# A change to a kernel

A Trainium2 kernel in raw Bass. Each change is traced through the code before it is run; then its result is given, and at the end why.

## The inputs

From the reference program:

~~~python
D_MODEL = 2048
BATCH = 1
SEQ = 256
DEPTH = 1
MIX_WIDTH = D_MODEL
ATTN_WIDTH = MIX_WIDTH // 2
LRU_WIDTH = MIX_WIDTH - ATTN_WIDTH
HEAD_DIM = 64
N_Q_HEADS = ATTN_WIDTH // HEAD_DIM
N_KV_HEADS = 4
Q_PER_KV = N_Q_HEADS // N_KV_HEADS
WINDOW = 128
BLOCK = 128
ROPE_THETA = 10000.0
LRU_BLOCK = 64
N_LRU_BLOCKS = LRU_WIDTH // LRU_BLOCK
CONV_WIDTH = 4
CONV_PAD_LEFT = 2
CONV_PAD_RIGHT = CONV_WIDTH - 1 - CONV_PAD_LEFT
LRU_C = 8.0
PEER_HEADS = 8
PEER_QDIM = 256
PEER_HALF = PEER_QDIM // 2
N_KEYS = 128
N_EXPERTS = N_KEYS * N_KEYS
PEER_TOPK = 16
PEER_CHUNK = 128
EPS = 1e-6
NEG = -1e30
Q_COLS = N_Q_HEADS * HEAD_DIM
KV_COLS = N_KV_HEADS * HEAD_DIM
IN_COLS = Q_COLS + 2 * KV_COLS + 2 * LRU_WIDTH
DEPTH_2 = 2
N_A_LAYERS = DEPTH_2 // 2
N_B_LAYERS = DEPTH_2 - N_A_LAYERS
SSD_EXPAND = 2
SSD_D_INNER = SSD_EXPAND * D_MODEL
SSD_HEAD_DIM = 64
SSD_N_HEADS = SSD_D_INNER // SSD_HEAD_DIM
SSD_N_GROUPS = 8
SSD_HEADS_PER_GROUP = SSD_N_HEADS // SSD_N_GROUPS
def setup_inputs(seed=0):
    out = dict(first_inputs(seed))
    for name, value in second_inputs(seed + 1).items():
        if name != "x":
            out[name + "_2"] = value
    return out
def setup_inputs(seed=0):
    import zlib
    import numpy as np
    out = dict(_drawn_inputs(seed))
    spreads = {}
    factors = {'sink': 8.0,
     'fwd_ba': 8.0,
     'fwd_bx': 8.0,
     'bwd_ba': 8.0,
     'bwd_bx': 8.0,
     'g_attn_out': 4.927,
     'g_lru_out': 5.356,
     'g_ffn': 8.0,
     'ada_b_2': 6.647,
     'ln_g_2': 3.938,
     'ln_b_2': 4.016,
     'a_conv_b_2': 8.0,
     'a_D_2': 8.0,
     'a_norm_g_2': 8.0}
    for name, (base, spread) in spreads.items():
        noise = np.random.default_rng([zlib.crc32(name.encode()), seed]).standard_normal(out[name].shape)
        drawn = base * np.exp(spread * noise) if base else spread * noise
        out[name] = __import__('jax').numpy.asarray(drawn.astype(out[name].dtype))
    for name, factor in factors.items():
        out[name] = (out[name] * factor).astype(out[name].dtype)
    return out
~~~

## The kernel

This version passes the check below. Parts that the changes do not touch are left out, as marked.

~~~python
from contextlib import ExitStack
import numpy as np
import concourse.bass as bass
from concourse import mybir
ALU = mybir.AluOpType
ACT = mybir.ActivationFunctionType
AX = mybir.AxisListType
F32 = mybir.dt.float32
F32R = mybir.dt.float32r
BF16 = mybir.dt.bfloat16
U32 = mybir.dt.uint32
ds = bass.ds
P = 128
S = 256
TT = S // P
# ... lines 16 to 86 left out
class Chain:
    def __init__(self, eng, sem):
        self.eng, self.sem, self.n = eng, sem, 0
        self.offset = None
    def __call__(self, instruction):
        self.post(instruction)
        self.wait()
    def post(self, instruction):
        instruction.then_inc(self.sem, 1)
        self.n += 1
    def wait(self, back=0):
        n = self.n - back
        self.eng.wait_ge(self.sem, n if self.offset is None else self.offset + n)
    def loop(self, j, per):
        self.start, self.per = self.n, per
        self.offset = j * per
    def end(self, trips):
        assert self.n - self.start == self.per, (self.n - self.start, self.per)
        self.n = self.start + self.per * trips
        self.offset = None
def build(nc, a, out):
    ctx = ExitStack()
    with ctx:
# ... lines 110 to 114 left out
        def sem(name):
            if name not in names:
                names[name] = ctx.enter_context(nc.semaphore(name))
            return names[name]
# ... lines 119 to 164 left out
        qn = sb("qn", [P, TT, QC], F32, mixer)
# ... lines 166 to 190 left out
        slots = sb("slots", [P, 3, TT * PH, TOPK], F32, route)
        rsum = sb("rsum", [P, TT * PH], F32, route)
        route.close()
        experts = ExitStack()
        hid1 = sb("hid1", [P, EB, S], F32, experts)
        hid = [hid0, hid1]
        hot1 = sb("hot1", [P, 2, 4, NK, 2], BF16, experts)
        iota2 = sb("iota2", [P, NK, 2], BF16, experts)
        hot2 = sb("hot2", [P, 2, 4, EB, 2], BF16, experts)
        hot2_gate = sb("hot2_gate", [P, 2, 3, 4, EB, 2], BF16, experts)
        ada = sb("ada", [P, 3, ADA], F32, experts)
        acc_up = sb("acc_up", [P, 2, ADA], F32, experts)
        acc_down = sb("acc_down", [P, 3, ADA], F32, experts)
        st2_hi = sb("st2_hi", [P, 2, S], F32R, experts)
        st2_lo = sb("st2_lo", [P, 2, S], F32R, experts)
        experts.close()
        final = ExitStack()
        row = sb("row", [P, D], F32, final)
        final.close()
        peer.close()
        ssd = ExitStack()
        xbc = sb("xbc", [P, BC, S], F32, ssd)
        spreading = ExitStack()
        gate_diag = sb("gate_diag", [P, 2, D], F32R, spreading)
        ada_a = sb("ada_a", [P, 3, ADA], F32, spreading)
        ada_acc_a = sb("ada_acc_a", [P, 3, ADA], F32, spreading)
        spreading.close()
        cbuf = sb("cbuf", [P, 2, S], F32, ssd)
        w_dt = sb("w_dt", [P, KC, SHEADS], F32, ssd)
        causal = sb("causal", [P, P], F32, ssd)
        causal_b = sb("causal_b", [P, P], BF16, ssd)
        ident_b = sb("ident_b", [P, P], BF16, ssd)
        dts = sb("dts", [SHEADS, 3, S], F32, ssd)
        step = ExitStack()
        dtt = sb("dtt", [SHEADS, 5, S], F32, step)
        step.close()
        decay_part = sb("decay_part", [SHEADS, 2, S + P], F32R, ssd)
        zt = sb("zt", [P, 2, S], F32, ssd)
        dtn = sb("dtn", [P, TT, SHEADS], F32, ssd)
        nacn = sb("nacn", [P, TT, SHEADS], F32, ssd)
        xs_st = sb("xs_st", [P, 4, S], F32, ssd)
        b_st = sb("b_st", [P, S], F32, ssd)
        pick_h = sb("pick_h", [SHEADS, 8, P], F32R, ssd)
        xd = sb("xd", [P, TT, 512], F32, ssd)
        cbm = sb("cbm", [P, 384], F32, ssd)
        ex = sb("ex", [P, 2, 384], F32, ssd)
        roots = ExitStack()
        rg = sb("rg", [P, SG * S], F32, roots)
        roots.close()
        ada_z = sb("ada_z", [P, 3, ADA], F32, ssd)
        ada_acc_z = sb("ada_acc_z", [P, 3, ADA], F32, ssd)
        mm_ = sb("mm_", [P, 2, 384], F32, ssd)
        sq = [xs_st[:, :, :], xd[:, :, :].rearrange("p t n -> p (t n)").rearrange("p (c s) -> p c s", s=S)]
        ssd.close()
        norms = ExitStack()
        Y = sb("Y", [P, TT, D], F32, norms)
        rows = sb("rows", [P, 2, D], F32, norms)
        norms.close()
        dil = ExitStack()
        k2T = sb("k2T", [P, DG * DH, S], F32, dil)
        v2n = sb("v2n", [P, TT, DG * DH * P], F32, dil)
        q2T = sb("q2T", [P, DG * DH, S], F32, dil)
        zn = sb("zn", [P, TT, DH * P], F32, dil)
        cd = sb("cd", [P, CD.n], F32, dil)
        q_st = sb("q_st", [P, DG, S], F32, dil)
        sc2 = sb("sc2", [P, 2, 9 * P], F32, dil)
        sm2 = sb("sm2", [P, 2, 8], F32, dil)
        dil.close()
        oT = k2T
        early = q2T[:, :, :].rearrange("p c s -> p (c s)")
        ada_k = early[:, 0:3 * ADA].rearrange("p (q n) -> p q n", n=ADA)
        ada_acc_k = early[:, 3 * ADA:6 * ADA].rearrange("p (q n) -> p q n", n=ADA)
        raw_loaded = [sem(f"raw_loaded{u}") for u in range(4)]
        hi_done, lo_done, tile_used = sem("hi_done"), sem("lo_done"), sem("tile_used")
        stage_hi_done, stage_lo_done = sem("stage_hi_done"), sem("stage_lo_done")
        consts_loaded, x_loaded, params_loaded = sem("consts_loaded"), sem("x_loaded"), sem("params_loaded")
        xt_turned, xt_hi_done, xt_lo_done = sem("xt_turned"), sem("xt_hi_done"), sem("xt_lo_done")
        act_free, dve_free = sem("act_free"), sem("dve_free")
        ACT_BLOCKS = {"gate": 0, "w_pq": 8, "up0": 24, "up1": 56, "up2": 88, "up3": 120, "z": 152, "k2": 184, "q2": 208}
        DVE_BLOCKS = {"rec": 0, "xbc": 8}
# ... lines 271 to 277 stand in the diff
        def st(first, second, s):
            return (first if s < 2 else second)[:, s % 2, :]
        def rotate(eng, link, tt, src, heads, outs):
            x = src.rearrange("p (h d) -> p h d", d=HD)
            n = heads * 32
            flat = rtmp[:, :, :].rearrange("p a s -> p (a s)")
            tmp = [flat[:, i * n:(i + 1) * n].rearrange("p (h d) -> p h d", d=32) for i in range(4)]
            cos, sin = (cw[:, CW[name] + tt * 32:CW[name] + tt * 32 + 32].unsqueeze(1).to_broadcast([P, heads, 32])
                        for name in ("cos", "sin"))
            link.post(eng.tensor_tensor(tmp[0], x[:, :, 0:32], cos, ALU.mult))
            link.post(eng.tensor_tensor(tmp[1], x[:, :, 32:64], sin, ALU.mult))
            link.post(eng.tensor_tensor(tmp[2], x[:, :, 32:64], cos, ALU.mult))
            link(eng.tensor_tensor(tmp[3], x[:, :, 0:32], sin, ALU.mult))
            for o in outs:
                link.post(eng.tensor_tensor(o[:, :, 0:32], tmp[0], tmp[1], ALU.subtract))
                link(eng.tensor_tensor(o[:, :, 32:64], tmp[2], tmp[3], ALU.add))
        def rotate_queries(eng, link, tt):
            rotate(eng, link, tt, qn[:, tt, :], NQ, [qn[:, tt, :].rearrange("p (h d) -> p h d", d=HD)])
        def rotate_keys(eng, link, tt):
            rotate(eng, link, tt, kvn[:, tt, 0:NKV * HD], NKV, [kdup[:, tt, :, r, :] for r in range(2)])
        def tile_source(name, j, u, half=0):
            if name in ("a_out", "b_out"):
                return a[name][2 * j + u // 2][:, (u % 2) * TILE:(u % 2 + 1) * TILE]
            if name[:-1] == "up":
                return a["u_emb"][4 * j + (2 * EB * int(name[-1]) + u)]
            if name[:-1] == "down":
                return a["v_emb"][8 * j + (2 * (EB * int(name[-1]) + u - EB * half) + half)]
            return a[name][4 * j + u]
        @block.sync
        def _(sp):
            sp.dma_start(X[:, :, :], a["x"]).then_inc(x_loaded, 16)
            sp.dma_start(cc[:, :], a["cc"]).then_inc(consts_loaded, 16)
            sp.dma_start(pc[:, :], a["pc"]).then_inc(params_loaded, 16)
            def weight(name, j, u, half=0):
                first = name == STREAM[0][0] and type(j) is int
                if not first:
                    sp.wait_ge(lo_done, 4 * (j + FIRST_BODY[name]) + u - 3)
                sp.dma_start(raw[:, u, :], tile_source(name, j, u, half)).then_inc(raw_loaded[u], 16)
            for name, n in STREAM:
                if name[:-1] == "down":
                    for half in range(2):
                        with sp.Fori(8 * half, 8 * half + 8) as j:
                            for u in range(4):
                                weight(name, j, u, half)
                    continue
                start = 0
                if name == STREAM[0][0]:
                    for u in range(4):
                        weight(name, 0, u)
                    start = 1
                with sp.Fori(start, n) as j:
                    for u in range(4):
                        weight(name, j, u)
            sp.wait_ge(sem("half_normed"), 2)
            sp.dma_start(out[:, 0, :], X[:, 0, :]).then_inc(sem("stored"), 16)
            sp.wait_ge(sem("out_ready"), 1)
            sp.dma_start(out[:, 1, :], X[:, 1, :]).then_inc(sem("stored"), 16)
            sp.wait_ge(sem("stored"), 32)
        @block.gpsimd
        def _(pool):
            pool.dma_start(cw[:, :], a["cw"]).then_inc(sem("window_loaded"), 16)
            pool.dma_start(sinkb[:, :], a["sink"].partition_broadcast(P)).then_inc(sem("window_loaded"), 16)
            pool.memset(wbd[:, :, :, :], 0.0).then_inc(sem("bd_zero"), 1)
            pool.wait_ge(sem("bd_zero"), 1)
            for kind in range(4):
# ... lines 343 to 348 stand in the diff
                pool.wait_ge(hi_done, 4 * body + u + 1)
                pool.tensor_tensor(w_lo[:, u, :], raw[:, u, :], w_hi[:, u, :].bitcast(F32), ALU.subtract)\
                    .then_inc(lo_done, 1)
            def lows(name):
                pool.wait_ge(lo_done, 4 * (FIRST_BODY[name] + 1))
                with pool.Fori(0, NB[name]) as j:
                    for u in range(4):
                        low(j + (FIRST_BODY[name] + 1), u)
            lows("up0")
            def ada_tile(stage, segment, k, q, slot, buffer):
                pool.wait_ge(sem(f"ada_used{slot}"), k + (ADA_LOADS[stage, slot] + 1))
                pool.dma_start(buffer[:, slot, :], a["ada_w"][3 * k + (48 * segment + q)])\
                    .then_inc(sem(f"ada_loaded{slot}"), 16)
            def ada_tiles(stage, k, buffer):
                for q in range(3):
                    ada_tile(stage, ADA_SEGMENT[stage], k, q, q, buffer)
            for quarter in range(1, QUARTERS):
                with pool.Fori(0, 16) as k:
                    for slot, segment in enumerate((0, 5)):
                        ada_tile(f"up{quarter}", segment, k, quarter - 1, slot, ada)
                down = f"down{quarter - 1 if quarter < 3 else 3}"
                with pool.Fori(0, 16) as k:
                    ada_tiles(down, k, ada)
            pool.wait_ge(sem("peer_added"), 2 * QUARTERS)
            pool.dma_start(row[:, :], a["rows"][0].partition_broadcast(P)).then_inc(sem("row_loaded"), 16)
            pool.wait_ge(sem("x3_done"), 1)
            pool.dma_start(w_dt[:, :, :], a["w_dt"]).then_inc(sem("w_dt_loaded"), 16)
            pool.dma_start(causal[:, :], a["causal"]).then_inc(sem("w_dt_loaded"), 16)
            lows("xbc")
            pool.wait_ge(sem("ssd_ready"), 1)
            with pool.Fori(0, SG) as g:
                pool.wait_ge(sem("xs_turned"), g + 1)
                pool.tensor_copy(xs_st[:, :, :], xbc[:, ds(4 * g, 4), :]).then_inc(sem("xs_staged"), 1)
                pool.wait_ge(sem("cb_product"), g + 1)
                pool.tensor_copy(b_st[:, :], one(xbc, g + XC)).then_inc(sem("b_staged"), 1)
                pool.wait_ge(sem("group_done"), g + 1)
                pool.tensor_copy(pick_h[:, :, :], cc[0:SHEADS, ds(8 * g + CC["ident"], 8)].unsqueeze(2)
                                 .to_broadcast([SHEADS, 8, P])).then_inc(sem("heads_staged"), 1)
                for i in range(2):
                    ada_tiles("z", 2 * g + i, ada_z)
            with pool.Fori(0, SG // 2) as j:
                for r in range(2):
                    pool.wait_ge(sem("group_squared"), 2 * j + r + 1)
                    pool.tensor_tensor(sq[r][:, 0:2, :], sq[r][:, 0:2, :], sq[r][:, 2:4, :], ALU.add)\
                        .then_inc(sem("pairs_summed"), 1)
                    pool.wait_ge(sem("pairs_summed"), 2 * j + r + 1)
                    pool.tensor_tensor(sq[r][:, 0, :], sq[r][:, 0, :], sq[r][:, 1, :], ALU.add)\
                        .then_inc(sem("chunks_summed"), 1)
            def norm_operands(n):
                for part in range(2):
                    pool.tensor_tensor(gate_diag[:, part, :].rearrange("p (c k) -> p c k", k=P),
                                       ident.unsqueeze(1).to_broadcast([P, KC, P]),
                                       gate_part[:, n, part, :].bitcast(F32).unsqueeze(2).to_broadcast([P, KC, P]),
                                       ALU.mult).then_inc(sem("gates_diagonal"), 1)
            def norm_rows(n):
                pool.wait_ge(sem("y_copied"), n + 1)
                for r in range(2):
                    pool.dma_start(rows[:, r, :], a["rows"][1 + 2 * n + r].partition_broadcast(P))\
                        .then_inc(sem("ln_rows_loaded"), 16)
            pool.wait_ge(sem("group_root"), 1)
            pool.wait_ge(sem("gates_split"), 1)
            norm_operands(0)
            with pool.Fori(0, 16) as k:
                ada_tiles("a_out", k, ada_a)
            norm_rows(0)
            pool.wait_ge(sem("x4_done"), 1)
            pool.dma_start(cd[:, :], a["cd"]).then_inc(sem("distances_loaded"), 16)
            with pool.Fori(0, 16) as k:
                ada_tiles("kv2", k, ada_k)
            pool.wait_ge(act_free, 2 + ACT_BLOCKS["q2"] + 24)
            with pool.Fori(0, DH) as h:
                pool.wait_ge(sem("head_scored"), h + 1)
                pool.tensor_copy(q_st[:, :, :],
                                 q2T[:, :, :].rearrange("p (g h) s -> p g h s", g=DG)[:, :, ds(h, 1), :]
                                 .rearrange("p g o s -> p g (o s)")).then_inc(sem("q_staged"), 1)
            pool.wait_ge(sem("q_staged"), DH)
            norm_operands(1)
            norm_rows(1)
        @block.tensor
        def _(pe):
# ... lines 429 to 537 left out
            def gate_block(b):
                if b < 2:
                    pe.wait_ge(sem("q_out"), 2)
# ... lines 541 to 543 left out
            def turn_heads():
                pe.wait_ge(sem("q_out"), 2)
                pe.wait_ge(sem("unit_read"), 16)
                pe.wait_ge(sem("rope_done"), 1)
# ... lines 548 to 664 left out
            pe.sem_inc(sem("gates_spread"), 2)
# ... lines 666 to 790 left out
            pe.sem_inc(sem("group_done"), 1)
            pe.sem_inc(sem("xs_turned"), 1)
            pe.sem_inc(sem("cb_product"), 1)
            pe.sem_inc(sem("y_product"), 2)
# ... lines 795 to 889 left out
            pe.sem_inc(sem("head_scored"), 1)
            pe.sem_inc(sem("head_turned"), 2)
# ... lines 892 to 937 left out
        def _(act):
# ... lines 939 to 978 left out
            act.sem_inc(act_free, 2)
# ... lines 980 to 1028 left out
            for tt in range(TT):
                act.activation(qn[:, tt, :], PS[:, 2 + 2 * tt:4 + 2 * tt, :].rearrange("p b n -> p (b n)"), ACT.Copy)\
                    .then_inc(sem("q_out"), 1)
# ... lines 1032 to 1040 left out
            act.activation(kvn[:, :, :], PS[:, 0:2, :], ACT.Copy).then_inc(sem("kv_out"), 1)
# ... lines 1042 to 1202 left out
            act.sem_inc(sem("conv_read"), 2)
# ... lines 1204 to 1225 left out
            act.sem_inc(sem("ssd_ready"), 1)
            act.sem_inc(sem("cb_done"), 1)
            act.sem_inc(sem("decays_read"), 2)
# ... lines 1229 to 1253 left out
            act.sem_inc(sem("group_summed"), 2)
# ... lines 1255 to 1299 left out
            act.sem_inc(sem("v2_out"), 1)
# ... lines 1301 to 1339 left out
        def _(dve):
            link = Chain(dve, dve_link)
# ... lines 1342 to 1389 left out
                for c in range(KC):
                    if c + 1 < KC:
                        shifted(c + 1)
                    link.wait(1 if c + 1 < KC else 0)
                    dve.tensor_tensor(xt_lo[:, c, :], xtmp[:, c % 2, :], xt_hi[:, c, :].bitcast(F32), ALU.subtract)\
                        .then_inc(xt_lo_done, 1)
            def row_norms(n):
                dve.wait_ge(sem("rms_root"), n)
                link(dve.reciprocal(stat[:, 12:14], stat[:, 2:4]))
                for tt in range(TT):
                    last = dve.tensor_scalar(diag[:, tt, :], ident, stat[:, 12 + tt:13 + tt], None, ALU.mult)
                last.then_inc(sem("diag_done"), 1)
            def softplus(o, x, e, t1, t2, t3):
                link(dve.tensor_scalar(t1, e, 2.0, None, ALU.add))
                link(dve.reciprocal(t1, t1))
                link(dve.tensor_tensor(t1, t1, e, ALU.mult))
                link(dve.tensor_tensor(t2, t1, t1, ALU.mult))
                link(dve.tensor_scalar(t3, t2, 1.0 / 17, None, ALU.mult))
                for n in range(15, 1, -2):
                    link(dve.scalar_tensor_tensor(t3, t3, 1.0 / n, t2, ALU.add, ALU.mult))
                link(dve.scalar_tensor_tensor(t3, t3, 1.0, t1, ALU.add, ALU.mult))
                link(dve.tensor_scalar(t1, x, 0.0, None, ALU.max))
                link(dve.scalar_tensor_tensor(o, t3, 2.0, t1, ALU.mult, ALU.add))
            def convolve(o, src, weight, centre):
                link(dve.tensor_scalar(o, src, weight(centre), None, ALU.mult))
                for t in range(4):
                    d = t - centre
                    if d < 0:
                        link(dve.scalar_tensor_tensor(o[:, -d:S], src[:, 0:S + d], weight(t), o[:, -d:S], ALU.mult, ALU.add))
                    if d > 0:
                        link(dve.scalar_tensor_tensor(o[:, 0:S - d], src[:, d:S], weight(t), o[:, 0:S - d], ALU.mult, ALU.add))
            dve.sem_inc(dve_free, 2)
            dve.wait_ge(consts_loaded, 16)
            dve.wait_ge(params_loaded, 16)
            row_norms(1)
            for u in range(4):
                low(0, u)
            turned(0, lambda c: pc[:, PC["g_mix"] + c:PC["g_mix"] + c + 1])
            lam = pc[:, PC["lam"]:PC["lam"] + 2 * LC]
            link(dve.tensor_scalar(spl[:, 0, :], lam, -1.0, None, ALU.mult))
            dve.scalar_tensor_tensor(spl[:, 1, :], lam, -1.0, lam, ALU.mult, ALU.min).then_inc(sem("lam_ready"), 1)
            dve.wait_ge(sem("lam_exp"), 1)
            softplus(spl[:, 5, :], spl[:, 0, :], spl[:, 1, :], spl[:, 2, :], spl[:, 3, :], spl[:, 4, :])
            link(dve.tensor_scalar(half_b[:, :], pc[:, PC["gate_b"]:PC["gate_b"] + 4 * LC], 0.5, None, ALU.mult))
            link(dve.tensor_scalar(spl[:, 6, :], spl[:, 5, :], 8.0, None, ALU.mult))
            dve.tensor_scalar(spl[:, 7, :], spl[:, 5, :], -8.0, None, ALU.mult).then_inc(sem("spl_done"), 1)
            def recurrent(i, b):
                convolve(one(convT, i), PS[:, b, 0:S], lambda t: pc[:, ds(4 * i + (PC["conv_w"] + t), 1)], 2)
                link(dve.tensor_scalar(one(convT, i), one(convT, i), pc[:, ds(i + PC["conv_b"], 1)], None, ALU.add))
                dve.sem_inc(dve_free, 1)
            recurrent.links = 5
            bodies("rec", recurrent)
            wide = lambda t: t.rearrange("p c s -> p (c s)")
            def inputs(dr):
                x = ii[:, dr, :, :]
                dve.wait_ge(sem("unit_read"), 12 + 4 * dr)
                link(dve.scalar_tensor_tensor(wide(x), wide(x), 1.0, wide(convT[:, :, :]), ALU.add, ALU.mult))
            def decay_squares(dr):
                dve.wait_ge(sem("decays_done"), dr + 1)
                if dr:
                    dve.wait_ge(sem("one_minus_done"), dr)
                link(dve.tensor_tensor(convT[:, :, :], aa[:, dr, :, :], aa[:, dr, :, :], ALU.mult))
            def one_minus(dr):
                dve.scalar_tensor_tensor(wide(rr[:, dr, :, :]), wide(convT[:, :, :]), 1.0, wide(rr[:, dr, :, :]),
                                         ALU.add, ALU.mult).then_inc(sem("one_minus_done"), 1)
                edge = 0 if dr == 0 else S - 1
                link(dve.memset(aa[:, dr, :, edge:edge + 1], 0.0))
            def drive(dr):
                x = ii[:, dr, :, :]
                dve.wait_ge(sem("root_done"), dr + 1)
                link(dve.scalar_tensor_tensor(wide(x), wide(x), 0.5, wide(rr[:, dr, :, :]), ALU.mult, ALU.mult))
            def scan(dr):
                a0, u0, o0 = wide(aa[:, dr, :, :]), wide(ii[:, dr, :, :]), wide(rr[:, dr, :, :])
                if dr:
                    a0, u0, o0 = a0[:, ::-1], u0[:, ::-1], o0[:, ::-1]
                link(dve.tensor_tensor_scan(o0, a0, u0, 0.0, ALU.mult, ALU.add))
            f = FIRST_BODY["q"] + 1
            q_work = {9: lambda: inputs(0), 10: lambda: inputs(1), 13: lambda: decay_squares(0), 14: lambda: one_minus(0)}
            for i in range(16):
                low(f + i // 4, i % 4)
                if i in q_work:
                    q_work[i]()
            f = FIRST_BODY["kv"] + 1
            dve.wait_ge(sem("window_loaded"), 32)
            def queries_rotated(tt):
                dve.wait_ge(sem("q_out"), tt + 1)
                rotate_queries(dve, link, tt)
            kv_work = {0: lambda: decay_squares(1), 1: lambda: one_minus(1), 2: lambda: queries_rotated(0),
                       4: lambda: queries_rotated(1), 6: lambda: drive(0)}
            for i in range(8):
                low(f + i // 4, i % 4)
                if i in kv_work:
                    kv_work[i]()
            dve.wait_ge(sem("kv_out"), 1)
            for tt in range(TT):
                rotate_keys(dve, link, tt)
            dve.sem_inc(sem("rope_done"), 1)
            steps = [(tt, g) for tt in range(TT) for g in range(NKV)]
            def maxima(n):
                tt, g = steps[n]
                dve.wait_ge(sem("scores_done"), n + 1)
                if n:
                    dve.wait_ge(sem("probs_done"), n)
                window = cw[:, CW["window"] + tt * S:CW["window"] + (tt + 1) * S].unsqueeze(1).to_broadcast([P, 4, S])
                dve.scalar_tensor_tensor(sc[:, :, :], banks(0, 2).rearrange("p (h s) -> p h s", s=S),
                                         HD ** -0.5, window, ALU.mult, ALU.add).then_inc(sem("scores_read"), 1)
                dve.wait_ge(sem("scores_read"), n + 1)
                link(dve.tensor_reduce(sm[:, n, 0, :], sc[:, :, :], AX.X, ALU.max))
                link(dve.tensor_tensor(sm[:, n, 0, :], sm[:, n, 0, :], sinkb[:, 4 * g:4 * g + 4], ALU.max))
                link(dve.tensor_tensor(sm[:, n, 1, :], sinkb[:, 4 * g:4 * g + 4], sm[:, n, 0, :], ALU.subtract))
                dve.tensor_scalar(sm[:, n, 0, :], sm[:, n, 0, :], -1.0, None, ALU.mult).then_inc(sem("max_done"), 1)
            def head_rows(n):
                tt, g = steps[n]
                dve.wait_ge(sem("probs_done"), n + 1)
                link(dve.tensor_tensor(sm[:, n, 1, :], sm[:, n, 1, :], sm[:, n, 2, :], ALU.add))
                link(dve.reciprocal(sm[:, n, 1, :], sm[:, n, 1, :]))
                dve.wait_ge(sem("pv_done"), n + 1)
                o = yn[:, tt, g * S:(g + 1) * S].rearrange("p (i r d) -> p r i d", i=2, r=2)
                dve.tensor_tensor(o, PS[:, 6, 0:S].rearrange("p (r i d) -> p r i d", r=2, i=2),
                                  sm[:, n, 1, :].rearrange("p (r i) -> p r i", r=2).unsqueeze(3)
                                  .to_broadcast([P, 2, 2, HD]), ALU.mult).then_inc(sem("attn_out"), 1)
            def both_directions():
                link(dve.tensor_tensor(rr[:, 0, :, :], rr[:, 0, :, :], rr[:, 1, :, :], ALU.add))
            gate_work = {1: lambda: scan(0), 2: lambda: drive(1), 3: lambda: scan(1), 4: both_directions}
            for b in range(8):
                for u in (2 * (b % 2), 2 * (b % 2) + 1):
                    low(FIRST_BODY["gate"] + b // 2 + 1, u)
                if b >= 1:
                    maxima(b - 1)
                if b >= 3:
                    head_rows(b - 3)
                if b in gate_work:
                    gate_work[b]()
            dve.wait_ge(sem("gate_done"), 1)
            dve.tensor_tensor(convT[:, :, :], rr[:, 0, :, :], gateT[:, :, :], ALU.mult).then_inc(sem("y_mixed"), 1)
            head_rows(5)
            maxima(7)
            head_rows(6)
            dve.wait_ge(sem("lru_root"), 1)
            link(dve.reciprocal(rstdb[:, 1, :], rstdb[:, 0, :]))
            def recurrent_scaled(c):
                dve.scalar_tensor_tensor(convT[:, c, :], convT[:, c, :], pc[:, PC["g_lru"] + c:PC["g_lru"] + c + 1],
                                         rstdb[:, 1, :], ALU.mult, ALU.mult).then_inc(sem("y_lru_done"), 1)
            def recurrent_low(c):
                dve.wait_ge(sem("y_high"), c + 1)
                dve.tensor_tensor(y_lo[:, LC + c, :], convT[:, c, :], y_hi[:, LC + c, :].bitcast(F32), ALU.subtract)\
                    .then_inc(sem("y_low"), 1)
            for c in range(4):
                recurrent_scaled(c)
            head_rows(7)
            for c in range(4):
                recurrent_scaled(4 + c)
                recurrent_low(c)
            row_norms(2)
            for c in range(4, LC):
                recurrent_low(c)
            def add_columns(tt, half):
                x = X[:, tt, half * TILE:half * TILE + TILE]
                dve.tensor_tensor(x, x, banks(4 * half + 2 * tt, 2), ALU.add).then_inc(sem("x_half"), 1)
            f = FIRST_BODY["w_out"] + 1
            for t in range(32):
                low(f + t // 4, t % 4)
                if t == 4:
                    for c in range(LC):
                        dve.wait_ge(sem("y_high"), LC + c + 1)
                        dve.scalar_tensor_tensor(y_lo[:, c, :], PS[:, 4 + c // 2, (c % 2) * S:(c % 2) * S + S],
                                                 pc[:, PC["g_attn"] + c:PC["g_attn"] + c + 1],
                                                 y_hi[:, c, :].bitcast(F32), ALU.mult, ALU.subtract)\
                            .then_inc(sem("y_low"), 1)
                if t in (17, 18):
                    if t == 17:
                        dve.wait_ge(tile_used, 4 * FIRST_BODY["w_out"] + 16)
                    add_columns(t - 17, 0)
            dve.wait_ge(tile_used, 4 * FIRST_BODY["w_out"] + 32)
            for tt in range(TT):
                add_columns(tt, 1)
            dve.wait_ge(sem("x_half"), 4)
            dve.sem_inc(sem("x1_done"), 1)
            dve.wait_ge(sem("x_squared"), 6)
            dve.tensor_tensor(stat[:, 0:2], stat[:, 0:2], stat[:, 14:16], ALU.add).then_inc(sem("sums_added"), 1)
# ... lines 1570 to 1628 left out
            for slot in range(3):
                dve.sem_inc(sem(f"ada_used{slot}"), 1)
            dve.sem_inc(sem("gates_applied"), 2)
# ... lines 1632 to 1782 left out
            with dve.Fori(0, NB["xbc"]) as j:
                link.loop(j, 8)
                for b in range(2):
# ... lines 1786 to 1789 left out
                    dve.sem_inc(dve_free, 1)
                    dve.sem_inc(sem("conv_done"), 1)
# ... lines 1792 to 1799 left out
            dve.sem_inc(sem("xd_done"), 1)
            dve.sem_inc(sem("mixed"), 2)
            dve.sem_inc(sem("y_added"), 2)
            dve.sem_inc(sem("y_gated"), 2)
            dve.sem_inc(sem("z_taken"), 2)
# ... lines 1805 to 1845 left out
            dve.sem_inc(sem("ssd_normed"), 1)
# ... lines 1847 to 1942 left out
            dve.sem_inc(sem("dist_added"), 1)
            dve.sem_inc(sem("head_out"), 1)
# ... lines 1945 to 2093 left out
~~~

## The check

Each version is built for the chip and then run in the instruction-level simulator with its race detector on. The run must end, and the outputs must be finite and agree with the reference within bounds. A version can fail by a data race, a semaphore race, a deadlock, NaN or inf, wrong values, a read of memory that it has not written, or a refusal by the build. The simulator fills memory that was never written with NaN and refuses most reads of bytes that still belong to an earlier tile. The race detector takes semaphore waits and drains, with what follows from them, as order. Queue order serves between TensorE's matmuls and transposes, except in the row-tile case below; on another engine it does not order a compute instruction's write after an earlier compute instruction's read, whatever the distance. It also counts as data races, when nothing orders them, two engines on one PSUM bank and 32-partition quadrant, reads included; two matmuls from different row tiles of one tiling mode into one bank and quadrant; and two Pool instructions in which different Q7 cores both read or both write the same 16 partitions, the cores being counted from each operand's start partition. A wait on an engine's compute instruction covers its earlier compute instructions. Most reads of SBUF or PSUM bytes last written under another tensor's name are refused, padding included.

## Change 1, to the kernel above

~~~diff
--- before.py
+++ after.py
@@ -271,7 +271,7 @@
         CHUNKS = {"down0": 0, "down1": 64, "down2": 128, "down3": 192, "a_out": 256, "b_out": 288}
         z_bank = (7, 2)
         GATE_UNITS = [(kind, pair) for kind in (0, 2, 1, 3) for pair in range(LC // 2)]
-        dve_link = sem("dve_link")
+        dve_link, pool_link = sem("dve_link"), sem("pool_link")
         block = ctx.enter_context(nc.Block())
         def one(tensor, i):
             return tensor[:, ds(i, 1), :].rearrange("p a s -> p (a s)")
@@ -343,6 +343,15 @@
                 for half in range(2):
                     pool.dma_start(wbd[64 * half:64 * half + 64, kind, :, 64 * half:64 * half + 64],
                                    a["gate_w"][kind, half]).then_inc(sem("bd_loaded"), 16)
+            link = Chain(pool, pool_link)
+            pool.wait_ge(sem("window_loaded"), 32)
+            for tt in range(TT):
+                pool.wait_ge(sem("q_out"), tt + 1)
+                rotate_queries(pool, link, tt)
+            pool.wait_ge(sem("kv_out"), 1)
+            for tt in range(TT):
+                rotate_keys(pool, link, tt)
+            pool.sem_inc(sem("rope_done"), 1)
             pool.wait_ge(sem("x1_done"), 1)
             pool.dma_start(skT, a["skT"]).then_inc(sem("keys_loaded"), 16)
             def low(body, u):
~~~

### Trace

1. Hunks in order.
 - Hunk 1: `dve_link, pool_link = sem("dve_link"), sem("pool_link")` adds one semaphore.
 - Hunk 2: on the Pool queue, after the `wbd` loads and before `pool.wait_ge(sem("x1_done"), 1)`, a `Chain` on `pool_link`. It waits for `window_loaded` 32 and `q_out` tt+1, calls `rotate_queries` twice, waits for `kv_out` 1, calls `rotate_keys` twice, and increments `rope_done`. Buffers: `qn`, `kvn`, `kdup`, `rtmp`, `cw`. No PSUM is touched.
 - No line is removed anywhere.

2. The semaphore. `names` creates `pool_link` on first use. Only the new Chain increments it. Each `rotate_queries` makes four posted temporaries plus two outputs, 6 increments; two calls give 12. Each `rotate_keys` makes 4 + 2·2 = 8; two calls give 16. The final value is 28. `offset` is None, so each wait uses the plain count. This count is consistent within Pool.

3. Are the operands legal on Pool? `rotate` uses `tensor_tensor` with mult, subtract and add on `qn`, `kvn`, `cw`, `rtmp` and `kdup`. `qn` is made by `sb`, and ACT copies PSUM into it in `act.activation(qn[:, tt, :], PS[...])`. `kvn` is filled by ACT in the same way. Pool therefore meets no PSUM operand. The declarations of `kvn`, `kdup` and `rtmp` are left out, so their places are not printed.

4. Is the Pool sequence ordered within itself? For tt=0, `tmp[0]`, `tmp[1]` and `tmp[2]` are posted, then `link(...)` on `tmp[3]` waits for count 4. The subtract writes columns 0:32 of each head from `tmp[0]`, `tmp[1]`; the add writes 32:64 from `tmp[2]`, `tmp[3]` and waits for 6. For tt=1 the first post overwrites `tmp[0]` after that wait. All accesses span partitions from 0, so each core keeps its own 16. Within Pool this closes.

5. Can Pool stall here? `q_out` is incremented by ACT once per tt, `kv_out` once. The `wbd` DMAs are already issued before the block, and the next Pool work waits for `x1_done`, which DVE raises much later. The printed lines show no cycle back into Pool from the q and kv phases.

6. Who else rotates? The DVE program is unchanged. `queries_rotated(tt)` does `dve.wait_ge(sem("q_out"), tt + 1)` and `rotate_queries(dve, link, tt)`. It is called from `kv_work` at i=2 and i=4. After `dve.wait_ge(sem("kv_out"), 1)` it runs `rotate_keys(dve, link, tt)` for both tt and ends with `dve.sem_inc(sem("rope_done"), 1)`. So both engines rotate.

7. Is anything ordering the two copies? Pool for tt=0 waits on `window_loaded` ≥ 32 and `q_out` ≥ 1. DVE for tt=0 waits on the same two thresholds, plus its own `low` and `one_minus` work. Neither waits on `pool_link` or, within this stretch, on the other's `dve_link`. Pool's first `tensor_tensor(tmp[0], x[:, :, 0:32], cos)` writes `rtmp` at flat 0..n, n = 16·32 = 512. DVE's first instruction writes the same 512 elements. Pool then writes `qn[:, 0, ...]` in place while DVE reads and writes that same `qn[:, 0, ...]`. The two engines run independently, so these are unordered write-write and read-write pairs on SBUF.

8. Might a later wait of DVE order it indirectly? Between `q_out` and `queries_rotated(0)` DVE runs `low` (waiting on signals in left-out lines for weight tiles), `decay_squares(1)` waiting on `decays_done`, and `one_minus(1)`. Any order would have to come from Pool after its rotation, and Pool's only outgoing signals there are `pool_link`, waited on by Pool alone, and `rope_done`, waited on by TensorE in `turn_heads`. In the opposite direction Pool's query rotation waits, besides its own `pool_link`, only for `window_loaded` and `q_out`, and neither waits for DVE's rotation. No order arises on the printed lines.

9. The keys: both engines also write `kdup[:, tt, :, r, :]` and reuse `rtmp` with n = 4·32 = 128. The same gap exists.

10. `rope_done`: two engines each add 1, and `pe.wait_ge(sem("rope_done"), 1)` can be met by either. That is a semaphore race, met after the rotations. Values would also suffer, because `qn` rotated in place twice turns through twice the angle, whereas `kdup` is rewritten from unrotated `kvn`.

11. Ranking. The `rtmp` and `qn` conflicts come first in program order and hold on every schedule, since no wait links the pair. The `rope_done` ambiguity and the doubled query rotation follow. The forecast is a data race between Pool and DVE on `rtmp` and `qn`.

Verdict before the run: it fails with a data race (chance of passing: 2 in 100).

### Result

The version failed with a data race.

~~~text
RaceCondition: Single-core race (core 0)
READ(qn) without proper synchronization with prior op WRITE(qn) which is Pool instruction #21, but this READ is only synchronized with Pool instructions through #7.
Prior Instruction I-1367 :  PL TensorTensor wait:S[pool_link]>=4 out=[dt.float32@qn_set:[[2048, 128], [64, 16], [1, 32]]] in=[dt.float32@qT_set:[[2048, 128], [1, 512]], dt.float32@qT_set+512:[[2048, 128], [1, 512]]] op=AluOpType.subtract  update:S[pool_link]++1
Current Instruction I-13409 : DVE TensorTensor wait:S[q_out]>=1 out=[dt.float32@qT_set:[[2048, 128], [1, 512]]] in=[dt.float32@qn_set:[[2048, 128], [64, 16], [1, 32]], dt.float32@cw_set:[[640, 128], [0, 16], [1, 32]]] op=AluOpType.mult  update:S[dve_link]++1
~~~

## Trying a fix

Steps 6 and 7 found this: DVE's I-13409, waiting only for `q_out` 1, reads `qn` that Pool's #21, I-1367, writes; its order reaches Pool's #7. Pool must be the only rotator, so DVE's query and key calls and its `rope_done` increment must go.

~~~diff
--- before.py
+++ after.py
@@ -1481,9 +1481,5 @@
             f = FIRST_BODY["kv"] + 1
             dve.wait_ge(sem("window_loaded"), 32)
-            def queries_rotated(tt):
-                dve.wait_ge(sem("q_out"), tt + 1)
-                rotate_queries(dve, link, tt)
-            kv_work = {0: lambda: decay_squares(1), 1: lambda: one_minus(1), 2: lambda: queries_rotated(0),
-                       4: lambda: queries_rotated(1), 6: lambda: drive(0)}
+            kv_work = {0: lambda: decay_squares(1), 1: lambda: one_minus(1), 6: lambda: drive(0)}
             for i in range(8):
                 low(f + i // 4, i % 4)
@@ -1491,7 +1487,4 @@
                     kv_work[i]()
             dve.wait_ge(sem("kv_out"), 1)
-            for tt in range(TT):
-                rotate_keys(dve, link, tt)
-            dve.sem_inc(sem("rope_done"), 1)
             steps = [(tt, g) for tt in range(TT) for g in range(NKV)]
             def maxima(n):
~~~

With one rotator, `rtmp`, `qn` and `kdup` have one writer in this stretch, and `rope_done` reaches 1 only after Pool's last `link` wait. DVE keeps its waits for `window_loaded` and `kv_out`, and `dve_link` counts are recomputed by `Chain`. The remaining risk is a left-out line that reuses these buffers and relied on DVE's order; TensorE's `rope_done` wait likely covers it, so passing is favoured. Chance of passing: 85 in 100.

The patched version passed the check.

The run confirms that a single rotating engine closes the race; it was not run on a chip. The patch cures the fault, adds no order and keeps the whole change. DVE's old wait on `kv_out` stays. The forecast's "one writer in this stretch" is wrong for `qn`: ACT's copy writes it too, ordered by `q_out`. Its cover for later reuse was a guess at left-out lines.

## Why change 1 failed

The rule that decides the case is that order between engines needs a semaphore wait, or what follows from waits and drains; it comes from the check. The Trainium skill's architecture overview also says that engines run in parallel and synchronize only through semaphores. Before the change DVE was the only rotator, with its `dve_link` waits giving order. A chip would be exposed too: DVE may read rotated, unrotated or mixed queries, and even a clean sequence would rotate twice.

The trace in hindsight. The forecast was right. Steps 6 to 8 decided it, and the result confirms the `qn` pair of step 7. The scratch overlap there is also visible, as both printed instructions use `qT_set` from offset 0, but it is not the reported pair. Step 1 has one false sentence: "No line is removed anywhere". The diff removes `dve_link = sem("dve_link")` and replaces it. Step 7's "Neither waits on `pool_link`" is also false as written: Pool's own `Chain` waits on `pool_link`, as step 8 says. What holds is that DVE does not wait on it. The counts 12, 16 and 28, and the sizes 512 and 128, recount correctly. Step 8 named DVE's `low`, whose body is left out, and limited its conclusion to the printed lines; the message settles that nothing DVE ran before the read, `low` included, ordered it after Pool's #21. Step 10's two `rope_done` increments and double query rotation were not run to a report; the patched version has neither.

To carry over. When work is moved to another engine, check that the old engine's copy is deleted, including its semaphore increment; two engines that wait only on the same producer are not ordered with each other, and an in-place update then races and is applied twice.
